# A change to a kernel

A Trainium2 kernel in Tile. Each change is traced through the code before it is run; then its result is given, and at the end why.

## The inputs

From the reference program:

~~~python
D_MODEL = 1024
BATCH = 1
SEQ = 512
DEPTH = 2
DEC_BATCH = 1
DEC_SEQ = 256
PAST_LEN = 128
HEAD_DIM = 64
N_ATT_HEADS = 8
D_ATT = N_ATT_HEADS * HEAD_DIM
D_CONV = D_MODEL - D_ATT
D_IN = 3 * D_ATT + 2 * D_CONV
CONV_KERNEL = 31
FFN_CONV_KERNEL = 3
D_FF = 2816
DILATED_PATTERNS = ((128, 1), (512, 4), (2048, 16))
N_BUCKETS = 32
REL_MAX_DIST = 1024
EPS = 1e-6
NEG = -1e30
ATT_SCALE = 1.0 / math.sqrt(HEAD_DIM)
kernel_name = "hybrid_dilated_conformer_encoder"
_drawn_inputs = setup_inputs
def setup_inputs(seed: int = 0) -> dict:
    key = jax.random.key(seed)
    ks = jax.random.split(key, 20)
    f32 = jnp.float32
    nrm = lambda k, shape, s: jax.random.normal(k, shape, f32) * s
    return {
        "x_prompt": nrm(ks[0], (BATCH, SEQ, D_MODEL), 1.0),
        "x_sample": nrm(ks[1], (DEC_BATCH, DEC_SEQ, D_MODEL), 1.0),
        "c_prompt": nrm(ks[2], (BATCH, D_MODEL), 1.0),
        "c_sample": nrm(ks[3], (DEC_BATCH, D_MODEL), 1.0),
        "rel_bias": nrm(ks[4], (N_BUCKETS, N_ATT_HEADS), 0.5),
        "norm1_g": 1.0 + nrm(ks[5], (DEPTH, D_MODEL), 0.05),
        "norm2_g": 1.0 + nrm(ks[6], (DEPTH, D_MODEL), 0.05),
        "w_ada": nrm(ks[7], (DEPTH, D_MODEL, 6 * D_MODEL), 0.5 * D_MODEL ** -0.5),
        "b_ada": nrm(ks[8], (DEPTH, 6 * D_MODEL), 0.02),
        "w_in": nrm(ks[9], (DEPTH, D_MODEL, D_IN), D_MODEL ** -0.5),
        "q_norm_g": 1.0 + nrm(ks[10], (DEPTH, HEAD_DIM), 0.05),
        "k_norm_g": 1.0 + nrm(ks[11], (DEPTH, HEAD_DIM), 0.05),
        "conv_dw_w": nrm(ks[12], (DEPTH, CONV_KERNEL, D_CONV), CONV_KERNEL ** -0.5),
        "conv_dw_b": nrm(ks[13], (DEPTH, D_CONV), 0.02),
        "conv_ln_g": 1.0 + nrm(ks[14], (DEPTH, D_CONV), 0.05),
        "conv_ln_b": nrm(ks[15], (DEPTH, D_CONV), 0.02),
        "w_out": nrm(ks[16], (DEPTH, D_MODEL, D_MODEL), D_MODEL ** -0.5),
        "w_up": nrm(ks[17], (DEPTH, D_MODEL, 2 * D_FF), D_MODEL ** -0.5),
        "ffn_dw_w": nrm(ks[18], (DEPTH, FFN_CONV_KERNEL, D_FF), FFN_CONV_KERNEL ** -0.5),
        "w_down": nrm(ks[19], (DEPTH, D_FF, D_MODEL), D_FF ** -0.5),
    }
def setup_inputs(seed=0):
    import zlib
    import numpy as np
    out = dict(_drawn_inputs(seed))
    spreads = {}
    factors = {'rel_bias': 3.025,
     'norm1_g': 4.844,
     'q_norm_g': 8.0,
     'k_norm_g': 8.0,
     'conv_dw_b': 8.0,
     'conv_ln_g': 4.951,
     'conv_ln_b': 8.0}
    for name, (base, spread) in spreads.items():
        noise = np.random.default_rng([zlib.crc32(name.encode()), seed]).standard_normal(out[name].shape)
        drawn = base * np.exp(spread * noise) if base else spread * noise
        out[name] = __import__('jax').numpy.asarray(drawn.astype(out[name].dtype))
    for name, factor in factors.items():
        out[name] = (out[name] * factor).astype(out[name].dtype)
    return out
~~~

## The kernel

This version passes the check below.

~~~python
import heapq
import math
from contextlib import ExitStack
import numpy as np
import concourse.bass as bass
import concourse.tile as tile
from concourse import mybir
from concourse._compat import with_exitstack
from concourse.masks import make_identity
F32 = mybir.dt.float32
F32R = mybir.dt.float32r
AF = mybir.ActivationFunctionType
ALU = mybir.AluOpType
PSUM = bass.MemoryType.PSUM
P = 128
D = 1024
NT = 768
S0, S1 = 512, 256
GROUPS = ((0, S0), (S0, S1))
L = 2
KD = D // P
HD = 64
NH = 8
DFF = 2816
NF = DFF // P
TAPS = 31
PAD = TAPS // 2
OFF1 = S0 + PAD
UPW = NT + 3 * PAD
ACW = NT + PAD
EPS = 1e-6
BIG = 1e30
CHUNKS = (4, 4, 4, 4, 2, 4)
RAW = 6
ACT = 32
AR = 2
PAIRS = 4
ADA_MIX = (2, 20)
ADA_FFN = (2, 56)
LIVE = 5
TABLES = 3
PTS = 3
AHEAD = 0.3
LATE = 0.5
CONV_SLACK = 0.6
SIDE_SLACK = 2.0
class Times:
    def __init__(self):
        self.free = {}
        self.ready = {}
    def of(self, *aps):
        return max([self.ready.get(a.tensor.name, 0.0) for a in aps] or [0.0])
def _width(a):
    return math.prod(list(a.shape)[1:])
class Engine:
    def __init__(self, times, engine, name):
        self.t, self.e, self.name = times, engine, name
        times.free[name] = 0.0
    def cost(self, op, out, ins, kw):
        n = max(_width(out), max([_width(a) for a in ins] or [0]) if op == "tensor_reduce" else 0)
        space = any(a.space == PSUM for a in ins)
        if self.name == "DVE":
            pointer = sum(_width(a) == 1 for a in ins) > 0 and op in ("scalar_tensor_tensor",)
            rate = 0.55 if op in ("tensor_scalar", "tensor_copy", "tensor_scalar_mul") and not space and n >= 64 else 1.042
            return (n * rate + 150 + 65 * pointer + 85 * ("accum_out" in kw)) / 1e3
        if self.name == "ACT":
            fixed = 160 if space else 200
            return (n * 0.833 + fixed + 80 * (not isinstance(kw.get("scale", 1.0), float)) + 190 * ("accum_out" in kw)) / 1e3
        if self.name == "POOL":
            return 2.4 if kw.get("op") == ALU.pow else (n * 2.15 + 200) / 1e3
        return 0.0
    def __getattr__(self, op):
        f = getattr(self.e, op)
        def call(*args, par=1, **kw):
            named = [kw[k] for k in ("out", "accum_out") if isinstance(kw.get(k), bass.AP)]
            ins = [a for k, a in kw.items() if isinstance(a, bass.AP) and k not in ("out", "accum_out")]
            plain = [a for a in args if isinstance(a, bass.AP)]
            outs = named if "out" in kw else plain[:1] + named
            ins += plain if "out" in kw else plain[1:]
            r = f(*args, **kw)
            t = self.t
            start = max(t.free[self.name], t.free["PE"] if self.name != "PE" else 0.0, t.of(*ins))
            if self.name == "PE":
                if op == "transpose":
                    d, late = 0.109, 0.2
                else:
                    m = args[2] if len(args) > 2 else kw["rhs"]
                    n = _width(m)
                    d = (n * 0.4336 + 7 if m.dtype == F32R else max(n * 1.7, 200)) / 1e3 / par
                    late = 0.2
                t.free["PE"] = start + d
                end = start + d + late
            else:
                end = t.free[self.name] = start + self.cost(op, outs[0], ins, kw)
                end += 0.06
            for o in outs:
                t.ready[o.tensor.name] = end
            return r
        return call
class Queue:
    def __init__(self, times, engine, issue):
        self.t, self.e, self.issue = times, engine, issue
    def dma_start(self, out, in_, **kw):
        r = self.e.dma_start(out=out, in_=in_, **kw)
        t = self.t
        size = _width(out) * 4 * (out.shape[0] / 128) / 4096
        start = max(t.free.get("DMA", 0.0), t.free["PE"], t.of(in_))
        t.free["DMA"] = start + 2.6 * size
        t.ready[out.tensor.name] = start + 1.7 + 3.4 * size
        return r
@with_exitstack
def encoder(ctx: ExitStack, tc: tile.TileContext, xT, cT, rel_bias, onehot, nlog, wada, wadaT, wada_g2, bada,
            norm_g, wada0, w_in, qk_g, conv_w, conv_v, w_out, w_up, ffn_w, w_down, yT):
    nc = tc.nc
    ctx.enter_context(tc.manual_schedule())
    times = Times()
    T, V, S, G = (Engine(times, e, n) for e, n in ((nc.tensor, "PE"), (nc.vector, "DVE"), (nc.scalar, "ACT"), (nc.gpsimd, "POOL")))
    Q, QG = Queue(times, nc.sync, 0), Queue(times, nc.gpsimd, 1)
    pool = lambda name, bufs, **k: ctx.enter_context(tc.tile_pool(name=name, bufs=bufs, **k))
    const = pool("const", 1)
    act = pool("act", ACT)
    wraw = pool("wraw", RAW)
    whl = pool("whl", PAIRS)
    att = pool("att", 4)
    small = pool("small", 6)
    psum = pool("psum", 8, space=PSUM)
    dram = pool("dram", 1, space=bass.MemoryType.DRAM)
    def at(name):
        return act.tile([P, NT], F32R, tag="act", name=name)
    def af(name):
        return act.tile([P, NT], F32, tag="act", name=name)
    def wide(name, w):
        return act.tile([P, w], F32, tag="wide", name=name, bufs=5)
    def bank(name):
        return psum.tile([P, 512], F32, tag="ps", name=name)
    busy = [0]
    def tmp(name, held=True):
        busy[0] += held
        return att.tile([P, 512], F32, tag="sp", name=name, bufs=6)
    def st(name, n):
        return small.tile([P, n], F32, tag=f"s{n}", name=name)
    seq = [0]
    due = []
    done = set()
    demand = {}
    side = {"gen": None}
    conv_bg = {"gen": None}
    beat = [0.0]
    def now():
        return times.free["PE"]
    def when(fn, *aps, late=0.0):
        seq[0] += 1
        heapq.heappush(due, (max(times.of(*aps), now()) + late, seq[0], fn))
    def after(dt, fn):
        when(fn, late=dt)
    def run_due():
        while due and due[0][0] <= now() + AHEAD:
            heapq.heappop(due)[2]()
    def slack(name):
        return times.free[name] - now()
    def conv_step(force=False):
        while conv_bg["gen"] is not None and (force or slack("DVE") < CONV_SLACK):
            r = next(conv_bg["gen"], 0)
            if r == 0:
                conv_bg["gen"] = None
            if r < 2 or force:
                return
    def side_step():
        if side["gen"] is not None and next(side["gen"], 0) == 0:
            side["gen"] = None
    def tick(main=True):
        run_due()
        if main:
            feed()
        conv_step()
        if main and side["gen"] is not None and slack("ACT") < SIDE_SLACK and slack("DVE") < SIDE_SLACK:
            side_step()
    def behind(name, fn, lead=0.6):
        after(max(slack(name) - lead, 0.0), fn)
    def wait(*keys):
        for key in keys:
            while key not in done:
                if key in demand:
                    demand.pop(key)()
                    continue
                if side["gen"] is not None and slack("ACT") < SIDE_SLACK and slack("DVE") < SIDE_SLACK:
                    side_step()
                conv_step()
                if due:
                    t, _, fn = heapq.heappop(due)
                    times.free["PE"] = max(now(), t)
                    fn()
                elif side["gen"] is not None:
                    side_step()
                elif conv_bg["gen"] is not None:
                    conv_step(True)
                elif key not in done:
                    raise RuntimeError(f"nothing left to emit for {key}")
    ident = const.tile([P, P], F32, name="ident")
    make_identity(nc, ident)
    ones = const.tile([P, 1], F32, name="ones")
    V.memset(ones, 1.0)
    mhalf = const.tile([P, 16], F32, name="mhalf")
    V.memset(mhalf, -0.5)
    sel = const.tile([P, 2], F32, name="sel")
    V.memset(sel, 0.0)
    for j in range(4):
        for g in range(2):
            V.tensor_copy(sel[32 * j:32 * j + 32, g:g + 1], ident[32 * j:32 * j + 32, 32 * j + g:32 * j + g + 1])
    def load_const(name, src):
        t = const.tile(list(src.shape), F32, name=name)
        Q.dma_start(t, src)
        return t
    c_sb = load_const("c_sb", cT)
    sc = const.tile([P, KD, 32], F32, name="sc")
    V.memset(sc, 0.0)
    S.activation(sc[:, :, 0:2], c_sb, AF.Silu)
    bada_sb = load_const("bada_sb", bada)
    ng_sb = load_const("ng_sb", norm_g)
    qkg_sb = load_const("qkg_sb", qk_g)
    x = [const.tile([P, NT], F32, name=f"x{j}") for j in range(KD)]
    for j in range(KD):
        Q.dma_start(x[j], xT[:, j, :])
    stream = []
    def ada_items(l, kind, js):
        return [("a", l, kind, j, q) for j in js for q in range(2)]
    def layer_items(l):
        mix = [w_in[l, u] for u in range(20)]
        mix += [w_out[l, u] for u in range(8)]
        ff, u0, f = [], 0, 0
        pend = 0
        for n, nk in enumerate(CHUNKS):
            hold = nk if n == len(CHUNKS) - 1 else 1
            for i in range(nk):
                ff += [w_up[l, 2 * f], w_up[l, 2 * f + 1]]
                f += 1
                if i == hold - 1:
                    ff += [w_down[l, u0 + q] for q in range(pend)]
                    u0 += pend
            pend = nk
        ff += [w_down[l, u0 + q] for q in range(pend)]
        return [("w", a) for a in mix], [("w", a) for a in ff]
    def spread(items, extra, first, last):
        out, n = [], 0
        for i, it in enumerate(items):
            out.append(it)
            while n < len(extra) and i >= first + n * (last - first) / len(extra):
                out.append(extra[n])
                n += 1
        return out
    for l in range(L):
        mix, ff = layer_items(l)
        if l == 0:
            mix = spread(mix, ada_items(0, 2, range(KD // 2)) + ada_items(0, 1, range(KD)), *ADA_MIX)
        if l + 1 < L:
            late = [("d", l + 1, 8 * c + j) for c in (1, 0, 2, 4, 3, 5) for j in range(KD)]
            if l == 0:
                late = [("d", 0, 40 + j) for j in range(KD)] + late
            ff = spread(ff, late, *ADA_FFN)
        stream += mix + ff
    raws = [it[1] if it[0] == "w" else wada[it[3] + KD * (it[2] == 2), it[4]] if it[0] == "a" else wada_g2[it[2] - 40] if it[1] == 0 else wadaT[it[1] - 1, it[2]] for it in stream]
    loaded = []
    state = {"item": 0, "live": 0, "n": 0, "fed": 0.0, "hold": True, "freed": 0}
    ready = []
    def load_ahead(limit=RAW):
        while len(loaded) < len(raws) and len(loaded) - state["freed"] < limit:
            r = wraw.tile([P, 8 * P], F32, tag="raw", name=f"raw{len(loaded)}", bufs=RAW + 1)
            Q.dma_start(r, raws[len(loaded)])
            loaded.append(r)
    mod = [const.tile([P, 48, 2], F32, name=f"mod{l}") for l in range(L)]
    A = [const.tile([P, 2, KD, 2], F32, name=f"A{l}") for l in range(L)]
    opened = {}
    def ada_rows(ps, w, k0):
        for k in range(w.shape[1]):
            c = 32 * ((k0 + k) % 4)
            T.matmul(ps[c:c + 32, :256], sc[:, k0 + k, :], w[:, k, :],
                     start=(k0 + k < 4), stop=(k0 + k >= 4), tile_position=(0, c), par=4)
    def ada_columns(l, kind, j, ps):
        r = small.tile([P, 256], F32, tag="ar", name=f"ar{l}{kind}{j}", bufs=AR)
        S.activation(r, ps[:, :256], AF.Copy)
        def second():
            p2 = bank(f"adb{l}{kind}{j}")
            cols = (8 + j, j) if kind == 0 else (32 + j, 24 + j) if kind == 1 else (16 + 2 * j, 17 + 2 * j)
            for i, c in enumerate(cols):
                T.matmul(p2[:, 2 * i:2 * i + 2], r[:, i * P:(i + 1) * P], sel, start=True, stop=True)
            for i, c in enumerate(cols):
                V.tensor_scalar_add(mod[l][:, c, :], p2[:, 2 * i:2 * i + 2], bada_sb[:, l, c:c + 1])
            if kind < 2:
                V.tensor_scalar(A[l][:, kind, j, :], mod[l][:, cols[0], :], 1.0, ng_sb[:, l, kind, j:j + 1],
                                        op0=ALU.add, op1=ALU.mult)
            done.add(("mod", l, kind, j))
        when(second, r)
    def ada(l, kind, j, q, r):
        if q == 0:
            opened[l, kind, j] = bank(f"ada{l}{kind}{j}")
        ps = opened[l, kind, j]
        ada_rows(ps, r.rearrange("p (k n) -> p k n", k=4), 4 * q)
        if q == 1:
            ada_columns(l, kind, j, ps)
    rows = {}
    def condition_rows():
        for g in range(2):
            t = rows[g] = att.tile([P, 1024], F32, tag="PT", name=f"cr{g}", bufs=3)
            for b in range(2):
                p = bank(f"cr{g}{b}")
                for k in range(4):
                    T.transpose(p[:, k * P:(k + 1) * P], sc[:, 4 * b + k, g:g + 1].to_broadcast([P, P]), ident)
                S.activation(t[:, 512 * b:512 * b + 512], p, AF.Copy)
        rows["out"] = att.tile([P, 1024], F32, tag="PT", name="cro", bufs=3)
    def ada_dots(l, t, r):
        if not rows:
            condition_rows()
        for g in range(2):
            V.tensor_tensor_reduce(out=rows["out"], in0=r, in1=rows[g], op0=ALU.mult, op1=ALU.add, scale=1.0,
                                           scalar=0.0, accum_out=mod[l][:, t, g:g + 1])
        if t % 8 == 7:
            c = t // 8
            m = mod[l][:, 8 * c:8 * c + 8, :]
            V.tensor_tensor(m, m, bada_sb[:, l, 8 * c:8 * c + 8].unsqueeze(2).to_broadcast([P, 8, 2]), op=ALU.add)
            if c in (1, 4):
                h = c // 4
                V.scalar_tensor_tensor(A[l][:, h], m, 1.0, ng_sb[:, l, h].unsqueeze(2).to_broadcast([P, KD, 2]),
                                               op0=ALU.add, op1=ALU.mult)
            if c in (0, 3):
                for j in range(KD):
                    done.add(("mod", l, c // 3, j))
    def consume():
        i = state["item"]
        it = stream[i]
        state["item"] += 1
        load_ahead()
        r = loaded[i]
        state["fed"] = now()
        if it[0] != "w":
            (ada if it[0] == "a" else ada_dots)(*it[1:], r)
            state["freed"] += 1
            load_ahead()
            return
        n = state["n"]
        state["n"] += 1
        state["live"] += 1
        hi = whl.tile([P, 8 * P], F32R, tag="hi", name=f"wh{n}")
        lo = wraw.tile([P, 8 * P], F32R, tag="raw", name=f"wl{n}", bufs=RAW + 1)
        S.activation(hi, r, AF.Copy)
        if n < 3:
            (G if n < 2 else V).tensor_tensor(lo, r, hi.bitcast(F32), op=ALU.subtract)
        else:
            S.activation(lo, r, AF.Copy, scale=-1.0)
            QG.dma_start(out=lo, in_=r, accum_op=ALU.add)
        ready.append((hi, lo))
    def feed():
        if not state["hold"] and state["item"] < len(stream) and now() - state["fed"] >= 1.3:
            if stream[state["item"]][0] == "w":
                go = len(ready) < 2 and state["live"] < PAIRS
            else:
                go = slack("DVE") < 1.0 or not ready
            if go:
                consume()
    def unit():
        while not ready:
            consume()
        return ready.pop(0)
    def release(n=1):
        state["live"] -= n
        state["freed"] += n
        load_ahead()
    def kslices(u):
        return [(u[0][:, k * P:(k + 1) * P], u[1][:, k * P:(k + 1) * P]) for k in range(8)]
    def three(ps, wh, wl, xh, xl, first, last):
        T.matmul(ps, wl, xh, start=first, stop=False)
        T.matmul(ps, wh, xl, start=False, stop=False)
        T.matmul(ps, wh, xh, start=False, stop=last)
    def span(g):
        o, w = GROUPS[g]
        return slice(o, o + w)
    def product(units, xs, name, keys=None):
        out = [[], []]
        for g, (o, w) in enumerate(GROUPS):
            pss = [bank(f"{name}_{i}{g}")[:, :w] for i in range(len(units))]
            n = len(units[0])
            for k in range(n):
                if keys:
                    wait((*keys, k, g))
                for ps, u in zip(pss, units):
                    three(ps, *u[k], xs[k][0][:, span(g)], xs[k][1][:, span(g)], k == 0, k == n - 1)
                    tick()
            out[g] = pss
        return [[out[0][i], out[1][i]] for i in range(len(units))]
    def rowcast(r, n, name):
        p = bank(name)
        for i in range(n):
            T.transpose(p[:, i * P:(i + 1) * P], r[:, i:i + 1].to_broadcast([P, P]), ident)
        return p
    def rstd(p, n, scale, name):
        v = st(name + "v", 16)
        V.tensor_scalar(v[:, :n], p, scale, EPS, op0=ALU.mult, op1=ALU.add)
        r = st(name + "r", 16)
        G.tensor_tensor(r[:, :n], v[:, :n], mhalf[:, :n], op=ALU.pow)
        return r
    def square_sums(l, h, g, hs):
        o, w = GROUPS[g]
        n = w // P
        tag = f"{l}{h}{g}"
        held = {}
        def add(j):
            sq = tmp(f"sq{tag}{j}", False)
            S.activation(sq[:, :w], x[j][:, span(g)], AF.Square)
            when(lambda: gather(j, sq), sq)
        def gather(j, sq):
            if j > 0:
                V.tensor_tensor(sq[:, :w], held["sq"][:, :w], sq[:, :w], op=ALU.add)
            held["sq"] = sq
            if j == KD - 1:
                when(sums, sq, late=LATE)
        def sums():
            p = bank(f"ns{tag}")
            for i in range(n):
                T.matmul(p[:, i:i + 1], held["sq"][:, i * P:(i + 1) * P], ones, start=True, stop=True)
            r = rstd(p[:, :n], n, 1.0 / D, f"n{tag}")
            when(lambda: cast(r), r, late=LATE)
        def cast(r):
            rb = rowcast(r, n, f"nb{tag}")
            when(lambda: tile_of(0, rb), rb)
        def tile_of(j, rb):
            if hs[j] is None:
                hs[j] = (at(f"h{l}{h}_{j}h"), at(f"h{l}{h}_{j}l"))
            wait(("mod", l, h, j))
            modulate(l, h, j, (g,), hs[j], (rb[:, :w],), G)
            if j + 1 < KD:
                behind("DVE", lambda: tile_of(j + 1, rb))
        return add
    def modulate(l, h, j, groups, h2, rb, lo_engine):
        parts = []
        for g, r in zip(groups, rb):
            w = GROUPS[g][1]
            t = tmp(f"t{l}{h}{j}{g}", False)[:, :w]
            V.tensor_tensor(t, x[j][:, span(g)], r, op=ALU.mult)
            V.tensor_scalar(t, t, A[l][:, h, j, g:g + 1], mod[l][:, 24 * h + j, g:g + 1], op0=ALU.mult, op1=ALU.add)
            parts.append((t, h2[0][:, span(g)], h2[1][:, span(g)]))
        for t, hi, lo in parts:
            S.activation(hi, t, AF.Copy)
        for t, hi, lo in parts:
            lo_engine.tensor_tensor(lo, t, hi.bitcast(F32), op=ALU.subtract)
        for g in groups:
            done.add(("h", l, h, j, g))
    def accumulate(l, gate, ot, g, ps):
        V.scalar_tensor_tensor(x[ot][:, span(g)], ps, mod[l][:, gate + ot, g:g + 1], x[ot][:, span(g)],
                                       op0=ALU.mult, op1=ALU.add)
    def part(l, gate, xs, name):
        nk = len(xs)
        for q in range(nk):
            u = kslices(unit())
            for i in range(8 // nk):
                ot = q * (8 // nk) + i
                (ps,) = product([u[i * nk:(i + 1) * nk]], xs, f"{name}_{ot}")
                for g in range(2):
                    accumulate(l, gate, ot, g, ps[g])
            release()
    def last_part(l, gate, xs, name, nxt, need=None):
        us = []
        for g, (o, w) in enumerate(GROUPS):
            if need:
                wait((need, g))
            add = nxt and square_sums(*nxt[:2], g, nxt[2])
            for ot in range(KD):
                if g == 0 and ot % 2 == 0:
                    us.append(kslices(unit()))
                ps = bank(f"{name}_{ot}{g}")[:, :w]
                for k in range(4):
                    three(ps, *us[ot // 2][4 * (ot % 2) + k], xs[k - 4][0][:, span(g)], xs[k - 4][1][:, span(g)], k == 0, k == 3)
                    tick()
                accumulate(l, gate, ot, g, ps)
                if nxt:
                    when(lambda add=add, ot=ot: add(ot), x[ot])
                else:
                    Q.dma_start(yT[:, ot, span(g)], x[ot][:, span(g)])
                if g == 1 and ot % 2:
                    release()
    def setup():
        c = {}
        c["qkg"] = qkg_sb
        c["cw"] = load_const("cw_sb", conv_w)
        c["cv"] = load_const("cv_sb", conv_v)
        c["fw"] = load_const("fw_sb", ffn_w)
        qs = const.tile([P, L], F32, name="qs_sb")
        V.tensor_scalar_mul(qs, c["qkg"][:, :, 0], -1.0 / math.sqrt(HD))
        c["qs"] = qs
        return c
    bt = dram.tile([NH, 1024], F32, name="bt")
    def bias_by_distance():
        rb_sb = const.tile([32, NH], F32, name="rb_sb")
        Q.dma_start(rb_sb, rel_bias)
        for b in range(2):
            oh = af(f"oh{b}")
            nl = af(f"nl{b}")
            Q.dma_start(oh[:32, :512], onehot[:, b * 512:(b + 1) * 512])
            Q.dma_start(nl[:NH, :512], nlog[:, b * 512:(b + 1) * 512])
            def half(b=b, oh=oh, nl=nl):
                p = bank(f"bt{b}")
                T.matmul(p[:NH, :], rb_sb, oh[:32, :512], start=True, stop=True)
                V.scalar_tensor_tensor(nl[:NH, :512], p[:NH, :], -1.0, nl[:NH, :512], op0=ALU.mult, op1=ALU.add)
                Q.dma_start(bt[:, b * 512:(b + 1) * 512], nl[:NH, :512])
            after(12.0 + b, half)
    tables = []
    def bias_table(l, h):
        t = att.tile([P, 896], F32, tag="G", name=f"G{l}_{h}", bufs=3)
        a = bt[h:h + 1, :]
        Q.dma_start(t, bass.AP(tensor=a.tensor, offset=a.offset, ap=[[1, P], [1, 896]]))
        tables.append(t)
    def backward(a):
        (ps, pn), (fs, fn) = a.ap
        return bass.AP(tensor=a.tensor, offset=a.offset + fs * (fn - 1), ap=[[ps, pn], [-fs, fn]])
    def mixer(l, K, hs, nxt):
        cat = [None] * KD
        up = [None] * 4
        acc = [None] * 4
        qT = [None] * 4
        kT = [None] * 4
        vt = [None] * 4
        key = ("h", l, 0)
        def gate_tile(i, pv, pg):
            up[i] = wide(f"up{l}_{i}", UPW)
            G.memset(up[i][:, 0:PAD], 0.0)
            G.memset(up[i][:, PAD + S0:OFF1 + PAD], 0.0)
            G.memset(up[i][:, UPW - PAD:UPW], 0.0)
            for g, (o, w) in enumerate(GROUPS):
                sg = tmp(f"sg{l}{i}{g}", False)
                S.activation(sg[:, :w], pg[g], AF.Sigmoid)
                o2 = PAD + (OFF1 if g else 0)
                V.tensor_tensor(up[i][:, o2:o2 + w], pv[g], sg[:, :w], op=ALU.mult)
            done.add(("up", i))
        def conv_taps():
            for i in range(4):
                while ("up", i) not in done:
                    yield 1
                a = acc[i] = wide(f"acc{l}_{i}", ACW)
                V.tensor_scalar(a, up[i][:, 0:ACW], K["cw"][:, l, i, 0:1], K["cv"][:, l, 0, i:i + 1],
                                        op0=ALU.mult, op1=ALU.add)
                yield 2
                for t in range(1, TAPS):
                    V.scalar_tensor_tensor(a, up[i][:, t:t + ACW], K["cw"][:, l, i, t:t + 1], a,
                                           op0=ALU.mult, op1=ALU.add)
                    yield 2
                when(lambda i=i: mean(i), a, late=LATE)
        mu = st(f"mu{l}", 16)
        def mean(i):
            p = bank(f"lm{l}{i}")
            for c in range(6):
                o = c * P if c < 4 else OFF1 + (c - 4) * P
                T.matmul(p[:, c:c + 1], acc[i][:, o:o + P], ones, start=True, stop=True)
            if i == 0:
                V.tensor_scalar_mul(mu[:, :6], p[:, :6], 1.0 / 512)
            else:
                V.scalar_tensor_tensor(mu[:, :6], p[:, :6], 1.0 / 512, mu[:, :6], op0=ALU.mult, op1=ALU.add)
            if i == 3:
                when(lambda: centre(0), mu, late=LATE)
        def centre(g):
            o, w = GROUPS[g]
            o2 = OFF1 if g else 0
            n = w // P
            mb = rowcast(mu[:, 4 * g:4 * g + n], n, f"lb{l}{g}")
            sq = []
            def one(i):
                if i < 4:
                    z = acc[i][:, o2:o2 + w]
                    V.tensor_tensor(z, z, mb[:, :w], op=ALU.subtract)
                    sq.append(tmp(f"ls{l}{g}{i}", False))
                    S.activation(sq[i][:, :w], z, AF.Square)
                if i > 1:
                    V.tensor_tensor(sq[i - 1][:, :w], sq[i - 2][:, :w], sq[i - 1][:, :w], op=ALU.add)
                if i < 4:
                    behind("DVE", lambda: one(i + 1))
                else:
                    when(lambda: variance(g, sq[3]), sq[3], late=LATE)
            one(0)
        def variance(g, sq):
            o, w = GROUPS[g]
            n = w // P
            p2 = bank(f"lv{l}{g}")
            for a in range(n):
                T.matmul(p2[:, a:a + 1], sq[:, a * P:(a + 1) * P], ones, start=True, stop=True)
            r = rstd(p2[:, :n], n, 1.0 / 512, f"lr{l}{g}")
            if g == 0:
                after(0.1, lambda: centre(1))
            when(lambda: scale_shift(g, r), r, late=LATE)
        def scale_shift(g, r):
            if ("att", 3) not in done or g == 1 and ("conv", 0) not in done:
                after(0.8, lambda: scale_shift(g, r))
                return
            o, w = GROUPS[g]
            o2 = OFF1 if g else 0
            rb = rowcast(r, w // P, f"lrb{l}{g}")
            zs = [a[:, o2:o2 + w] for a in acc]
            def one(i):
                if i < 4:
                    if cat[4 + i] is None:
                        cat[4 + i] = (at(f"cch{l}{i}"), at(f"ccl{l}{i}"))
                    z = zs[i]
                    V.tensor_tensor(z, z, rb[:, :w], op=ALU.mult)
                    S.activation(z, z, AF.Silu, scale=K["cv"][:, l, 1, i:i + 1], bias=K["cv"][:, l, 2, i:i + 1])
                    S.activation(cat[4 + i][0][:, span(g)], z, AF.Copy)
                if i > 0:
                    hi, lo = cat[3 + i]
                    V.tensor_tensor(lo[:, span(g)], zs[i - 1], hi[:, span(g)].bitcast(F32), op=ALU.subtract)
                if i < 4:
                    behind("DVE", lambda: one(i + 1))
                else:
                    done.add(("conv", g))
            one(0)
        def tokens(hh, name, evacuate):
            us = [unit() for _ in range(2)]
            us = [(a.rearrange("p (k n) -> p k n", k=4), b.rearrange("p (k n) -> p k n", k=4)) for a, b in us]
            for pr in range(3):
                ps = bank(f"{name}{l}{hh}{pr}")
                for a in range(2):
                    sl = slice((2 * pr + a) * P, (2 * pr + a + 1) * P)
                    for k in range(KD):
                        three(ps[:, a * 256:(a + 1) * 256], hs[k][0][:, sl], hs[k][1][:, sl],
                              us[k // 4][0][:, k % 4, :], us[k // 4][1][:, k % 4, :], k == 0, k == KD - 1)
                        tick()
                evacuate(pr, ps)
            release(2)
        def values(hh):
            for hp in (2 * hh, 2 * hh + 1):
                vt[hp] = af(f"v{l}_{hp}")
            def evacuate(pr, ps):
                for i in range(2):
                    S.activation(vt[2 * hh + i][:, pr * 256:(pr + 1) * 256].rearrange("p (a n) -> p a n", a=2),
                                         ps.rearrange("p (a n) -> p a n", a=2)[:, :, i * P:(i + 1) * P], AF.Copy)
            tokens(hh, "v", evacuate)
            done.add(("v", hh))
        def qk(hh, t):
            dst = (qT, kT)[t]
            for hp in (2 * hh, 2 * hh + 1):
                dst[hp] = af(f"{'qk'[t]}T{l}_{hp}")
            gain = K["qs"][:, l:l + 1] if t == 0 else K["qkg"][:, l, 1:2]
            def evacuate(pr, ps):
                tag = f"{l}{t}{hh}{pr}"
                heads = lambda a: a.rearrange("p (a d) -> p a d", d=HD)
                sq = tmp(f"hq{tag}")
                S.activation(sq, ps, AF.Square)
                def moments():
                    ss = st(f"hs{tag}", 16)
                    V.tensor_reduce(out=ss[:, :8], in_=heads(sq), op=ALU.add, axis=mybir.AxisListType.X)
                    busy[0] -= 1
                    r = rstd(ss[:, :8], 8, 1.0 / HD, f"hr{tag}")
                    when(lambda: scale(r), r)
                def scale(r):
                    qn = tmp(f"hn{tag}")
                    V.tensor_tensor(heads(qn), heads(ps), r[:, :8].unsqueeze(2).to_broadcast([P, 8, HD]), op=ALU.mult)
                    when(lambda: turn(qn), qn, late=LATE)
                def turn(qn):
                    pt = bank(f"hb{tag}")
                    for a in range(2):
                        for i in range(2):
                            T.transpose(pt[:, i * 256 + a * P:i * 256 + (a + 1) * P],
                                                qn[:, a * 256 + i * P:a * 256 + (i + 1) * P], ident)
                    busy[0] -= 1
                    for i in range(2):
                        S.activation(dst[2 * hh + i][:, pr * 256:(pr + 1) * 256],
                                             pt[:, i * 256:(i + 1) * 256], AF.Copy, scale=gain)
                    if pr == 2:
                        done.add(("qk"[t], hh))
                when(moments, sq)
            tokens(hh, "qk"[t], evacuate)
        def attention():
            steps = [(hp, g, qh, qi) for hp in range(4) for g, (o, w) in enumerate(GROUPS) for qh in range(w // 256)
                     for qi in range(2)]
            live = [0]
            pts = {}
            split = {}
            for n in range(TABLES):
                bias_table(l, n)
            base = len(tables) - TABLES
            last = {}
            for n, (hp, g, qh, qi) in enumerate(steps):
                last[hp] = n
            def part_of(hp, t):
                x = (qT, kT)[t][hp]
                hi, lo = (at(f"{'qk'[t]}{c}{l}_{hp}") for c in "hl")
                S.activation(hi, x, AF.Copy)
                V.tensor_tensor(lo, x, hi.bitcast(F32), op=ALU.subtract)
                split[hp, t] = (hi, lo)
            def start(n):
                hp, g, qh, qi = steps[n]
                o, w = GROUPS[g]
                i = 2 * qh + qi
                nk = w // P
                tag = f"{l}{hp}{g}{i}"
                (q_hi, q_lo), (k_hi, k_lo) = split[hp, 0], split[hp, 1]
                banks = [bank(f"s{tag}{s}") for s in range(2)]
                for m, (q, k) in enumerate(((q_lo, k_hi), (q_hi, k_lo), (q_hi, k_hi))):
                    for s in range(2):
                        T.matmul(banks[s][:, :w], q[64 * s:64 * s + 64, o + i * P:o + (i + 1) * P],
                                 k[64 * s:64 * s + 64, o:o + w], start=(m == 0), stop=(m == 2), par=1.35)
                for s in range(2):
                    live[0] += 1
                    one(n, s, banks[s])
                tick(False)
            def one(n, s, ps):
                hp, g, qh, qi = steps[n]
                o, w = GROUPS[g]
                i = 2 * qh + qi
                nk = w // P
                tag = f"{l}{hp}{g}{i}{s}"
                hold = {}
                nm = st(f"nm{tag}", 1)
                den = small.tile([P, 1], F32, tag="den", name=f"den{tag}")
                def soft():
                    sp = hold["sp"] = tmp(f"sp{tag}")
                    G = tables[base + 2 * hp + s]
                    c0 = 384 - P * i
                    V.tensor_tensor_reduce(out=sp[:, :w], in0=ps[:, :w], in1=backward(G[:, 896 - c0 - w:896 - c0]),
                                                   op0=ALU.add, op1=ALU.min, scale=1.0, scalar=3e38, accum_out=nm)
                    S.activation(sp[:, :w], sp[:, :w], AF.Exp, scale=-1.0, bias=nm, accum_out=den)
                    if last[hp] == n and 2 * hp + s + TABLES < NH:
                        bias_table(l, 2 * hp + s + TABLES)
                    when(normal, den)
                def normal():
                    sp = hold["sp"]
                    V.reciprocal(den, den)
                    S.activation(sp[:, :w], sp[:, :w], AF.Copy, scale=den)
                    when(turn, sp, late=LATE)
                def turn():
                    sp = hold["sp"]
                    busy[0] -= 1
                    if qi == 0:
                        pts[hp, g, qh, s] = att.tile([P, 4, 256], F32, tag="PT", name=f"PT{tag}", bufs=PTS)
                    PT = pts[hp, g, qh, s]
                    pt = bank(f"tp{tag}")
                    for kt in range(nk):
                        T.transpose(pt[:, kt * P:(kt + 1) * P], sp[:, kt * P:(kt + 1) * P], ident)
                    S.activation(PT[:, :nk, qi * P:(qi + 1) * P], pt[:, :w].rearrange("p (k q) -> p k q", k=nk), AF.Copy)
                    live[0] -= 1
                    if s == 1 and qi == 1:
                        when(values_, PT, pts[hp, g, qh, 0], late=LATE)
                def values_():
                    po = bank(f"o{tag}")
                    for kt in range(nk):
                        for s_ in range(2):
                            T.matmul(po[64 * s_:64 * s_ + 64, :256],
                                             vt[hp][:, o + kt * P:o + (kt + 1) * P][:, HD * s_:HD * s_ + HD],
                                             pts[hp, g, qh, s_][:, kt, :], start=(kt == 0), stop=(kt == nk - 1), skip_group_check=True, par=2)
                    if cat[hp] is None:
                        cat[hp] = (at(f"cah{l}{hp}"), at(f"cal{l}{hp}"))
                    hi, lo = cat[hp]
                    sl = slice(o + qh * 256, o + (qh + 1) * 256)
                    S.activation(hi[:, sl], po[:, :256], AF.Copy)
                    V.tensor_tensor(lo[:, sl], po[:, :256], hi[:, sl].bitcast(F32), op=ALU.subtract)
                    if g == 1:
                        done.add(("att", hp))
                when(soft, ps)
            made = set()
            for n, (hp, g, qh, qi) in enumerate(steps):
                for t in range(2):
                    while ("qk"[t], hp // 2) not in done:
                        yield 1
                    if (hp, t) not in made:
                        made.add((hp, t))
                        part_of(hp, t)
                        yield 1
                while ("v", (hp - 1) // 2 if hp else 0) not in done or live[0] + 2 > LIVE or busy[0] > 3:
                    yield 1
                start(n)
                yield 1
        for k in list(done):
            if k[0] in ("up", "q", "k", "v", "att", "conv"):
                done.discard(k)
        conv_bg["gen"] = conv_taps()
        if l == 0:
            us = [kslices(ready.pop(0)) for _ in range(3)]
            ada_first(1)
            r = [[bank(f"c0_{i}{g}")[:, :w] for g, (o, w) in enumerate(GROUPS)] for i in range(3)]
            for k in range(KD):
                if k + 2 < KD:
                    ada_first(k + 2)
                else:
                    state["hold"] = False
                if k + 1 < KD:
                    after(0.0, lambda k=k: first_tile(k + 1, rb0))
                wait((*key, k, 1))
                for i in range(3):
                    for g, (o, w) in enumerate(GROUPS):
                        three(r[i][g], *us[i][k], hs[k][0][:, span(g)], hs[k][1][:, span(g)], k == 0, k == KD - 1)
                        tick()
            release(3)
            gate_tile(0, r[0], r[1])
            pv = r[2]
            (pg,) = product([kslices(unit())], hs, f"c{l}_1")
            release()
            gate_tile(1, pv, pg)
            after(4.0, bias_by_distance)
        else:
            us = [kslices(unit()) for _ in range(2)]
            r = product(us, hs, f"c{l}_0", key)
            release(2)
            gate_tile(0, *r)
        for i in range(2 - l, 4):
            (pv,) = product([kslices(unit())], hs, f"cv{l}_{i}")
            release()
            (pg,) = product([kslices(unit())], hs, f"cg{l}_{i}")
            release()
            gate_tile(i, pv, pg)
        values(0)
        qk(0, 0)
        qk(0, 1)
        side["gen"] = attention()
        qk(1, 0)
        qk(1, 1)
        values(1)
        wait(("att", 0), ("att", 1))
        part(l, 16, cat[0:2], f"pa{l}")
        wait(("att", 2), ("att", 3))
        part(l, 16, cat[2:4], f"pb{l}")
        wait(("conv", 0))
        last_part(l, 16, cat, f"pc{l}", nxt, "conv")
    def ffn(l, K, hs, nxt):
        key = ("h", l, 1)
        def hidden(f, ua, ug):
            gc = af(f"gc{l}_{f}")
            hi, lo = at(f"hh{l}_{f}"), at(f"hl{l}_{f}")
            for g, (o, w) in enumerate(GROUPS):
                z = gc[:, o:o + w]
                w0, w1, w2 = (K["fw"][:, l, f, t:t + 1] for t in range(3))
                S.activation(z, ug[g], AF.Copy, scale=w1)
                V.scalar_tensor_tensor(z[:, 1:], ug[g][:, :w - 1], w0, z[:, 1:], op0=ALU.mult, op1=ALU.add)
                V.scalar_tensor_tensor(z[:, :w - 1], ug[g][:, 1:], w2, z[:, :w - 1], op0=ALU.mult, op1=ALU.add)
                S.activation(z, z, AF.Gelu_apprx_tanh)
                V.tensor_tensor(z, ua[g], z, op=ALU.mult)
            S.activation(hi, gc, AF.Copy)
            G.tensor_tensor(lo, gc, hi.bitcast(F32), op=ALU.subtract)
            return hi, lo
        f = 0
        pend = []
        for n, nk in enumerate(CHUNKS):
            hold = nk if n == len(CHUNKS) - 1 else 1
            hid = []
            for i in range(nk):
                if f == 0:
                    us = [kslices(unit()) for _ in range(2)]
                    a, g = product(us, hs, f"u{l}_{f}", key)
                    release(2)
                else:
                    (a,) = product([kslices(unit())], hs, f"a{l}_{f}")
                    release()
                    (g,) = product([kslices(unit())], hs, f"g{l}_{f}")
                    release()
                hid.append(hidden(f, a, g))
                f += 1
                if i == hold - 1 and pend:
                    part(l, 40, pend, f"pd{l}_{n}")
            pend = hid
        last_part(l, 40, pend, f"pe{l}", nxt)
    first = []
    def load_first(n):
        while len(first) < min(KD, n):
            j = len(first)
            parts = []
            for q, (k0, k1) in enumerate(((0, 3), (3, 6), (6, 8))):
                t = af(f"ad0{j}{q}").rearrange("p (k n) -> p k n", k=3)
                Q.dma_start(t[:, :k1 - k0, :], wada0[j, k0:k1].rearrange("k p n -> p k n"))
                parts.append((t[:, :k1 - k0, :], k0))
            first.append(parts)
    def ada_first(j):
        load_first(j + 5)
        ps = bank(f"ada00{j}")
        for t, k0 in first[j]:
            ada_rows(ps, t, k0)
        ada_columns(0, 0, j, ps)
    load_first(1)
    load_ahead(3)
    load_first(5)
    load_ahead(5)
    hs = [None] * KD
    def first_norm():
        sq = None
        for j in range(KD):
            t = af(f"sq{j}")
            S.activation(t, x[j], AF.Square)
            if sq is not None:
                V.tensor_tensor(t, sq, t, op=ALU.add)
            sq = t
        p = bank("ns00")
        for i in range(6):
            T.matmul(p[:, i:i + 1], sq[:, i * P:(i + 1) * P], ones, start=True, stop=True)
        r = rstd(p[:, :6], 6, 1.0 / D, "n00")
        ada_first(0)
        rb = af("rb0")
        for g, (o, w) in enumerate(GROUPS):
            pb = rowcast(r[:, 4 * g:4 * g + w // P], w // P, f"nb00{g}")
            V.tensor_copy(rb[:, span(g)], pb[:, :w])
        return rb
    def first_tile(j, rb):
        wait(("mod", 0, 0, j))
        hs[j] = (at(f"h00_{j}h"), at(f"h00_{j}l"))
        modulate(0, 0, j, range(2), hs[j], [rb[:, span(g)] for g in range(2)], V)
    rb0 = first_norm()
    consume()
    first_tile(0, rb0)
    for _ in range(2):
        consume()
    K = setup()
    for l in range(L):
        h2 = [None] * KD
        mixer(l, K, hs, (l, 1, h2))
        h3 = [None] * KD
        ffn(l, K, h2, (l + 1, 0, h3) if l + 1 < L else None)
        hs = h3
def _bucket(rel):
    n = -rel
    half = 16
    ret = (n < 0).astype(np.int32) * half
    n = np.abs(n)
    max_exact = half // 2
    large = max_exact + (np.log(np.maximum(n, 1) / max_exact) / np.log(1024 / max_exact)
                         * (half - max_exact)).astype(np.int32)
    large = np.minimum(large, half - 1)
    return (ret + np.where(n < max_exact, n, large)).astype(np.int32)
def _distance_constants():
    d = 511 - np.arange(1024)
    onehot = np.zeros((32, 1024), np.float32)
    onehot[_bucket(d), np.arange(1024)] = 1.0
    count = np.zeros(1024, np.int64)
    for window, dil in ((128, 1), (512, 4), (2048, 16)):
        count += (d % dil == 0) & (np.abs(d) <= (window // (2 * dil)) * dil)
    nlog = np.where(count > 0, -np.log(np.maximum(count, 1)), BIG).astype(np.float32)
    return onehot, np.ascontiguousarray(np.broadcast_to(nlog, (NH, 1024)))
def _tiles(w, nk, nn):
    l, k, n = w.shape
    w = w.reshape(l, k // (P * nk), nk, P, n // nn, nn)
    return np.ascontiguousarray(w.transpose(0, 4, 1, 3, 2, 5)).reshape(l, n // nn, k // (P * nk), P, nk * nn)
def _parts(w, chunks):
    out, k0 = [], 0
    for nk in chunks:
        no = 8 // nk
        c = w[:, k0 * P:(k0 + nk) * P].reshape(L, nk, P, nk, no, P)
        out.append(c.transpose(0, 3, 2, 4, 1, 5).reshape(L, nk, P, 8 * P))
        k0 += nk
    return np.ascontiguousarray(np.concatenate(out, 1))
def _layout(i):
    f = {k: np.asarray(v) for k, v in i.items()}
    xs = np.concatenate([f["x_prompt"][0], f["x_sample"][0]], 0)
    cs = np.concatenate([f["c_prompt"], f["c_sample"]], 0)
    onehot, nlog = _distance_constants()
    col = lambda a: np.ascontiguousarray(np.moveaxis(a.reshape(*a.shape[:-1], -1, P), -1, 0))
    ca = np.ascontiguousarray
    w_in = f["w_in"]
    feat = _tiles(w_in, 8, P)[:, :, 0]
    tok = _tiles(w_in[:, :, :1536], 4, 256)
    half = lambda t, hh: [tok[:, 2 * t + hh, q] for q in range(2)]
    order = [feat[:, 12 + i + 4 * s] for i in range(4) for s in range(2)]
    order += half(2, 0) + half(0, 0) + half(1, 0) + half(0, 1) + half(1, 1) + half(2, 1)
    w_up = _tiles(f["w_up"], 8, P).reshape(L, 2, NF, P, 8 * P).transpose(0, 2, 1, 3, 4).reshape(L, 2 * NF, P, 8 * P)
    wa = f["w_ada"].reshape(L, 2, 4, P, 6, KD, P)
    wa = wa[0]
    wg = wa[:, :, :, 2].reshape(2, 4, P, KD // 2, 2, P).transpose(3, 0, 2, 1, 4, 5)
    ws = [np.stack([wa[:, :, :, a], wa[:, :, :, b]], 4).transpose(3, 0, 2, 1, 4, 5) for a, b in ((1, 0), (4, 3))]
    wa0 = ws[0].transpose(0, 1, 3, 2, 4, 5).reshape(KD, KD, P, 256)
    wa = np.concatenate([ws[1], wg]).reshape(KD + KD // 2, 2, P, 8 * P)
    return {
        "xT": ca(xs.T.reshape(KD, P, NT).transpose(1, 0, 2)),
        "cT": ca(cs.T.reshape(KD, P, 2).transpose(1, 0, 2)),
        "rel_bias": ca(f["rel_bias"]),
        "onehot": onehot,
        "nlog": nlog,
        "wada": ca(wa),
        "wadaT": ca(f["w_ada"][1:].reshape(L - 1, D, 48, P).transpose(0, 2, 3, 1)),
        "wada_g2": ca(f["w_ada"][0, :, 5 * D:].reshape(D, KD, P).transpose(1, 2, 0)),
        "bada": col(f["b_ada"]),
        "norm_g": col(np.stack([f["norm1_g"], f["norm2_g"]], 1)),
        "wada0": ca(wa0),
        "w_in": np.stack(order, 1),
        "qk_g": ca(np.stack([np.concatenate([f[n], f[n]], 1) for n in ("q_norm_g", "k_norm_g")], 1).transpose(2, 0, 1)),
        "conv_w": ca(f["conv_dw_w"].reshape(L, TAPS, 4, P).transpose(3, 0, 2, 1)),
        "conv_v": col(np.stack([f["conv_dw_b"], f["conv_ln_g"], f["conv_ln_b"]], 1)),
        "w_out": _parts(f["w_out"], (2, 2, 4)),
        "w_up": w_up,
        "ffn_w": ca(f["ffn_dw_w"].reshape(L, 3, NF, P).transpose(3, 0, 2, 1)),
        "w_down": _parts(f["w_down"], CHUNKS),
    }
def kernel(**inputs):
    import concourse.bacc as bacc
    from concourse.bass_utils import run_bass_kernel_spmd
    nc = bacc.Bacc("TRN2", target_bir_lowering=False, num_devices=1, dynamic_dma_scratch_size=1024)
    arrays, args = {}, []
    for name, a in _layout(inputs).items():
        arrays[f"in_{name}"] = a
        args.append(nc.dram_tensor(f"in_{name}", a.shape, mybir.dt.from_np(a.dtype), kind="ExternalInput").ap())
    args.append(nc.dram_tensor("out_y", (P, KD, NT), F32, kind="ExternalOutput").ap())
    with tile.TileContext(nc) as tc:
        encoder(tc, *args)
    r = run_bass_kernel_spmd(nc, [arrays], core_ids=[0])
    y = r.results[0]["out_y"].transpose(2, 1, 0).reshape(NT, D)
    return y[None, :S0].copy(), y[None, S0:].copy()
~~~

## The check

Each version is built for the chip and then run in the instruction-level simulator with its race detector on. The run must end, and the outputs must be finite and agree with the reference within bounds. A version can fail by a data race, a semaphore race, a deadlock, NaN or inf, wrong values, a read of memory that it has not written, or a refusal by the build. The simulator fills memory that was never written with NaN and refuses most reads of bytes that still belong to an earlier tile. Tile gives a tile its slot at its first write; tiles of one tag take their slots in the order in which the code first writes them, while other ready work may be reordered; a deadlock over slots is found when the kernel is built.

## Change 1, to the kernel above

~~~diff
--- before.py
+++ after.py
@@ -37,6 +37,7 @@
 PAIRS = 4
 ADA_MIX = (2, 20)
 ADA_FFN = (2, 56)
+MIX = (0, 1, 2, 3, 8, 9, 10, 11, 12, 13, 4, 5, 14, 15, 16, 17, 6, 7, 18, 19)
 LIVE = 5
 TABLES = 3
 PTS = 3
@@ -44,6 +45,7 @@
 LATE = 0.5
 CONV_SLACK = 0.6
 SIDE_SLACK = 2.0
+DIRECT = 2.0
 class Times:
     def __init__(self):
         self.free = {}
@@ -225,7 +227,7 @@
     def ada_items(l, kind, js):
         return [("a", l, kind, j, q) for j in js for q in range(2)]
     def layer_items(l):
-        mix = [w_in[l, u] for u in range(20)]
+        mix = [w_in[l, u] for u in MIX]
         mix += [w_out[l, u] for u in range(8)]
         ff, u0, f = [], 0, 0
         pend = 0
@@ -342,7 +344,7 @@
         hi = whl.tile([P, 8 * P], F32R, tag="hi", name=f"wh{n}")
         lo = wraw.tile([P, 8 * P], F32R, tag="raw", name=f"wl{n}", bufs=RAW + 1)
         S.activation(hi, r, AF.Copy)
-        if n < 3:
+        if n < 3 or not ready and slack("DVE") < DIRECT:
             (G if n < 2 else V).tensor_tensor(lo, r, hi.bitcast(F32), op=ALU.subtract)
         else:
             S.activation(lo, r, AF.Copy, scale=-1.0)
@@ -352,8 +354,11 @@
         if not state["hold"] and state["item"] < len(stream) and now() - state["fed"] >= 1.3:
             if stream[state["item"]][0] == "w":
                 go = len(ready) < 2 and state["live"] < PAIRS
+            elif stream[state["item"]][0] == "d":
+                go = slack("DVE") < 1.0 or not ready
             else:
-                go = slack("DVE") < 1.0 or not ready
+                load_ahead()
+                go = not ready or state["item"] < len(loaded) and times.of(loaded[state["item"]]) <= now()
             if go:
                 consume()
     def unit():
@@ -667,6 +672,8 @@
             steps = [(hp, g, qh, qi) for hp in range(4) for g, (o, w) in enumerate(GROUPS) for qh in range(w // 256)
                      for qi in range(2)]
             live = [0]
+            held = [0]
+            turned = {}
             pts = {}
             split = {}
             for n in range(TABLES):
@@ -723,8 +730,12 @@
                     when(turn, sp, late=LATE)
                 def turn():
                     sp = hold["sp"]
+                    if held[0] == PTS if qi == 0 else (hp, g, qh, s) not in pts:
+                        after(0.4, turn)
+                        return
                     busy[0] -= 1
                     if qi == 0:
+                        held[0] += 1
                         pts[hp, g, qh, s] = att.tile([P, 4, 256], F32, tag="PT", name=f"PT{tag}", bufs=PTS)
                     PT = pts[hp, g, qh, s]
                     pt = bank(f"tp{tag}")
@@ -732,9 +743,12 @@
                         T.transpose(pt[:, kt * P:(kt + 1) * P], sp[:, kt * P:(kt + 1) * P], ident)
                     S.activation(PT[:, :nk, qi * P:(qi + 1) * P], pt[:, :w].rearrange("p (k q) -> p k q", k=nk), AF.Copy)
                     live[0] -= 1
-                    if s == 1 and qi == 1:
-                        when(values_, PT, pts[hp, g, qh, 0], late=LATE)
+                    if qi == 1:
+                        turned[hp, g, qh] = turned.get((hp, g, qh), 0) + 1
+                        if turned[hp, g, qh] == 2:
+                            when(values_, *(pts[hp, g, qh, s_] for s_ in range(2)), late=LATE)
                 def values_():
+                    held[0] -= 2
                     po = bank(f"o{tag}")
                     for kt in range(nk):
                         for s_ in range(2):
@@ -795,18 +809,22 @@
             r = product(us, hs, f"c{l}_0", key)
             release(2)
             gate_tile(0, *r)
-        for i in range(2 - l, 4):
+        def conv_in(i):
             (pv,) = product([kslices(unit())], hs, f"cv{l}_{i}")
             release()
             (pg,) = product([kslices(unit())], hs, f"cg{l}_{i}")
             release()
             gate_tile(i, pv, pg)
+        if l:
+            conv_in(1)
         values(0)
         qk(0, 0)
         qk(0, 1)
         side["gen"] = attention()
+        conv_in(2)
         qk(1, 0)
         qk(1, 1)
+        conv_in(3)
         values(1)
         wait(("att", 0), ("att", 1))
         part(l, 16, cat[0:2], f"pa{l}")
~~~

### Trace

1. The hunks, in order.
- `MIX`: new order of the 20 `w_in` units.
- `DIRECT = 2.0`: a threshold on modelled VectorE slack.
- `layer_items`: `mix` is built from `MIX`; this sets the order in which tags `raw` and `hi` are filled.
- `consume`: the `tensor_tensor` form of `lo` is also taken for n ≥ 3, on `V`; operands `lo` and `r` (tag `raw`, 7 slots), `hi` (4 slots).
- `feed`: "d" items keep the old gate; "a" items get a new one and a `load_ahead()` call.
- `attention`: counters `held`, `turned`.
- `turn`: deferral by `after(0.4, turn)`; tag `PT`, 3 slots; `sp` 6 slots.
- `turn`/`values_`: `values_` is scheduled after both heads' `qi == 1` turns; `held[0] -= 2`.
- `mixer`: loop replaced by `conv_in(i)`, with 2 and 3 emitted during attention; tags `wide` (5), `act` (32), `ps` (8 banks).

2. Does each `unit()` get the intended weights? `order` holds conv i value/gate at 2i, 2i+1, then v0 8-9, q0 10-11, k0 12-13, q1 14-15, k1 16-17, v1 18-19. New consumption: conv 0 and 1 (layer 0 through three `ready.pop(0)` and one `unit()`, layer 1 through `product(us, …)` and `conv_in(1)`) take 0-3; `values(0)` 8,9; `qk(0, 0)` 10,11; `qk(0, 1)` 12,13; `conv_in(2)` 4,5; `qk(1, 0)` 14,15; `qk(1, 1)` 16,17; `conv_in(3)` 6,7; `values(1)` 18,19. This equals `MIX` term by term, and `spread` inserts by position only.

3. Is the direct `lo` legal and complete? `V.tensor_tensor(lo, r, hi.bitcast(F32), op=ALU.subtract)` has both inputs in SBUF from partition 0 over 1024 columns, writes all of `lo`, and reads `hi` written one line above. It yields r − hi, the residual that `three` needs. The condition parses as `n < 3 or (not ready and slack < DIRECT)`. Slots: `load_ahead` keeps `len(loaded) - freed ≤ 6`, each `r` dies once its `lo` is written, so 6 occupants plus one `lo` in the making fill `RAW + 1` = 7 under either form.

4. Does the new gate index past `loaded`? `state["item"] < len(loaded)` short-circuits the lookup. Can `loaded[i]` in `consume` be missing? At most `PAIRS` = 4 units are consumed and unreleased through `feed`, and `unit()` consumes only with `ready` empty, so `item - freed < 6` and `load_ahead` supplies it.

5. Can a delayed "a" item leave `mod` unwritten at first read? The stream is strictly sequential: the 24 extras sit at positions 2 + 0.75n, the gate items (n = 0..7) by position 8, the last (n = 23, 19.25) after position 20, the first `w_out` unit. `unit()` drains them to reach later weights. Gate columns 16-23 are first read in `pa0`; `tile_of` calls `wait(("mod", l, h, j))` for the rest. Banks: `q == 0` opens one bank and the next item is either its `q == 1` or a "w" unit. The gate passes whenever `ready` is empty, so the bank likely stays open for only a few units.

6. `turn` by hand. The test reads `(held[0] == PTS) if qi == 0 else (key not in pts)`. Group A = (0,0,0): step 0 turns s0, s1, held 1, 2. Step 1 turns write columns 128-255, `turned` reaches 2, `values_` is queued. Group B step 2: s0 takes the third slot, held 3; s1 defers until `values_` of A makes held 1. Both `qi` halves of both tiles are written before `values_` reads `[:, kt, :]` for kt < nk, since a `qi == 1` turn needs the entry that its `qi == 0` turn creates and writes in the same call. The closure's `hp, g, qh` are the same for either s. Last group (3,1,0): `values_` adds `("att", 3)`.

7. Can the deferral starve? `start` needs `live + 2 ≤ 5`. A stall requires held 3 with no group completable; the state to examine is A-s0, B-s0, B-s1 held and A-s1 waiting. B's step 2 starts after steps 0 and 1, and A-s1's `qi == 0` chain was queued two steps earlier on the same modelled engines, so it turns first unless deferred; a deferred turn retries within 0.4. Even with B holding two slots, live is A-s1 twice plus nothing, step 3 may start, B completes and frees two. With three groups holding one slot each, deferred chains would number at least 2+2+1 with steps unstarted past `LIVE`; A's and B's four deferred chains give live 4 and bar C's start. So `held` always drains.

8. `sp` slots. `busy[0] -= 1` now follows the deferral, so a deferred `sp` stays counted, and `busy[0] > 3` bars new starts. New neighbours: `gate_tile` takes `sg` tiles uncounted during attention. Up to 5 live chains plus one `sg` makes 6; the reader of `sg` is the next line on VectorE, so it frees at once. A seventh tile would wait on a deferred `turn` emitted later on TensorE; this depends on modelled times and cannot be counted exactly here.

9. `wide` slots. Order: up0, acc0, up1, acc1, up2, acc2, up3, acc3. `up[i]` dies at its tap 30. Worst emission: up3 written with acc0, acc1, up1 and up2 alive makes 5; acc2 then needs up1, whose last tap precedes it on VectorE. A sixth tile also arises if all four ups precede acc1, and then up0 is already read out when acc1 is written. `conv_taps` yields 1 until `("up", i)` is done, and `conv_step` returns on `r < 2`. No cycle forms.

10. PSUM and `act`. `conv_in` holds 4 banks until `gate_tile`; beside it attention takes 2 score banks per step, a transpose bank and `po`, each read by instructions emitted soon after, and an open ada bank may add one. Layer 0's passing prologue holds 6 plus ada banks. A ninth bank stalls only if its freeing reader depends on later TensorE work; `pv`'s reader does depend on `pg`, which makes this the tight place. `act`: 16 `hs`, vt 2, qT/kT 4, split 4, cat 2 per finished pair gives 28-30 during `conv_in(2)`, which takes no `act` tile. The later peak matches the old order.

11. Stall of attention: steps of hp 2 need `("q",1)`, `("k",1)`, and `start` for hp 3 needs `("v", 1)`. For hp 2 the gate is `("v", 0)`, yet `values_` reads `vt[2]`; `conv_in(3)` now lies between `qk(1, 1)` and `values(1)`. `("k", 1)` is set a few µs into `conv_in(3)`, which runs 2 × 8 × 3 × (0.229 + 0.118) ≈ 17 µs. If hp 0-1 were finished by then, `vt[2]` would be `None` or unwritten. Their 12 steps compete with 31-tap convolutions on VectorE under `SIDE_SLACK`, from `conv_in(2)` on, about 70 µs of main work plus their own. Whether hp 2 reaches `values_` that early is not decidable by hand.

12. Weighing. No fault is certain: weight order, `lo`, `mod` and `PT` close on quoted lines. Possible are an early `vt[2]` read (step 11) and a slot deadlock (steps 8, 10). The riskiest new access is the `PT` allocation, closed by `held[0] == PTS`. The forecast is a pass, with moderate confidence.

Verdict before the run: it passes the check (chance of passing: 62 in 100).

### Result

The version read memory that it had not written, or went out of bounds.

~~~text
RuntimeError: Attempt to read data for sbuf tensor v0_2_2945 (id: 422) accessed memory that's potentially conflicting with
  - kh0_1_2146 (line 131, id: 304)
~~~

## Trying a fix

Step 11 found it: `v0_2` is layer 0's `vt[2]`, and `kh0_1`, a key part of hp 1, is likely its slot's earlier tile. `conv_in(3)` exposed the gate `("v", (hp - 1) // 2 if hp else 0)`. `start` must wait for `("v", hp // 2)`, before taking banks, `sp` or `PT`.

~~~diff
--- before.py
+++ after.py
@@ -774,5 +774,5 @@
                         part_of(hp, t)
                         yield 1
-                while ("v", (hp - 1) // 2 if hp else 0) not in done or live[0] + 2 > LIVE or busy[0] > 3:
+                while ("v", hp // 2) not in done or live[0] + 2 > LIVE or busy[0] > 3:
                     yield 1
                 start(n)
~~~

`("v", 1)` is added only after the last evacuation of `values(1)`, so every read of `vt[2]` is emitted after its writes, in both layers; heads 0 and 1 keep their gate. The main path reaches `values(1)` without waiting on attention, so the gate opens. The `act` count there is about 30 of 32: 16 + 4 + 2 + 4 + 4. A later bank or `sp` stall may still be hidden, but a pass is likely. Chance of passing: 77 in 100.

The patched version passed the check.

The run confirms the cure of the stale read; the patched version was not run on a chip. The gate orders more than needed: hp 2's scores and softmax, which read no `vt`, are now held until `values(1)` is done. `if g == 1` still marks `("att", hp)` without checking that group 0's `values_` ran.

## Why change 1 failed

The rule comes from the code and the check: Tile orders conflicting accesses as the code emits them, so a read emitted before its write does not wait for it and meets whatever the slot held, and here the simulator refused that read. Before the change only modelled timing protected these lines: about 34 µs of `qk(1, 0)` and `qk(1, 1)` before `values(1)`, against about 67 µs with the two `conv_in` calls. A chip would multiply the probabilities of heads 4 and 5 by stale key data in the columns not yet written (not run).

The trace in hindsight. Step 11 quoted the faulty gate, then left it as "not decidable by hand". Step 12 called the `PT` allocation "the riskiest new access" and forecast a pass, although the `vt[2]` read was an access that no line closed. That forecast rested on hp 0-1 still lagging, which no step checked.

Step 11 also drew the window too small: "If hp 0-1 were finished by then" looks only at `conv_in(3)`. `done.add(("v", hh))` follows the whole of `tokens`, which ticks after every `three`, so the exposure lasts another 17 µs. The message shows it: `v0_2` exists only once `values(1)` has begun, so the failing read fell in that part. Adding the printed costs gives about 84 µs from `side["gen"] = attention()` to `("v", 1)`, against 51 µs before, for the same 12 steps plus two of hp 2. That sum does not date `values_` for hp 2, but it was a reason to rank the stale read first.

Step 8's `sp` count left out the `hq` and `hn` tiles of `qk`. The slot deadlock suspected in steps 8 and 10 did not show when the patched version was built.

To carry over. When a change moves a producer or a consumer in a kernel whose callbacks are emitted by a time model, check that each consumer's gate key implies that the tile it actually reads has been written, for every index. An order that holds only through modelled timing can be right in one version, but a change to the emitted work can break it, so it should weigh on the forecast.
